# A change to a kernel

A Trainium2 kernel in raw Bass. Each change is traced through the code before it is run; then its result is given, and at the end why.

## The inputs

From the reference program:

~~~python
D_MODEL = 2048
BATCH = 1
SEQ = 256
DEPTH = 2
GRID_W = 64
N_MIXERS = 2
HEAD_DIM = 128
A_HEADS = 16
A_KV_HEADS = 4
ROPE_THETA = 10000.0
A_Q_BLOCK = 128
A_QKV_WIDTH = (A_HEADS + 2 * A_KV_HEADS) * HEAD_DIM
B_GROUPS = ((128, 1), (512, 4), (2048, 16))
B_HEADS_PER_GROUP = 8
B_Q_BLOCK = 64
B_WIDTH = len(B_GROUPS) * B_HEADS_PER_GROUP * HEAD_DIM
B_QKV_WIDTH = 3 * B_WIDTH
REL_BUCKETS = 32
REL_MAX_DISTANCE = 1024
D_FF = 5632
CONV_WIDTH = 3
EPS = 1e-6
NEG_INF = -1e30
N_A_LAYERS = (DEPTH + 1) // 2
N_B_LAYERS = DEPTH // 2
N_MIXERS_2 = 4
GROUP_WIDTH = D_MODEL // N_MIXERS_2
MIX_WIDTH = N_MIXERS_2 * GROUP_WIDTH
N_HEADS = GROUP_WIDTH // HEAD_DIM
Q_BLOCK = 128
RMS_EPS = 1e-6
NEG_INF_2 = -1e30
CMP_LEN = 32
CMP_STRIDE = 16
CMP_HIDDEN = HEAD_DIM
SEL_LEN = 64
SEL_TOPN = 16
WINDOW = 512
FORCED_BONUS = 1e6
MLA_Q_RANK = 384
MLA_KV_RANK = 128
MLA_NOPE = 128
MLA_ROPE = 64
MLA_V = 128
IN_WIDTH = sum(width for _, width in IN_SPLITS)
_drawn_inputs = setup_inputs
def setup_inputs(seed=0):
    out = dict(first_inputs(seed))
    for name, value in second_inputs(seed + 1).items():
        if name != "x":
            out[name + "_2"] = value
    return out
def setup_inputs(seed=0):
    import zlib
    import numpy as np
    out = dict(_drawn_inputs(seed))
    spreads = {}
    factors = {'a_q_gain': 8.0,
     'a_k_gain': 8.0,
     'mix_norm': 6.259,
     'conv_b': 3.063,
     'post_norm_g_2': 2.674,
     'nsa_cmp_pos_k_2': 55.004,
     'nsa_cmp_pos_v_2': 7.559,
     'mla_q_norm_g_2': 8.0,
     'mla_kv_norm_g_2': 8.0}
    for name, (base, spread) in spreads.items():
        noise = np.random.default_rng([zlib.crc32(name.encode()), seed]).standard_normal(out[name].shape)
        drawn = base * np.exp(spread * noise) if base else spread * noise
        out[name] = jnp.asarray(drawn.astype(out[name].dtype))
    for name, factor in factors.items():
        out[name] = (out[name] * factor).astype(out[name].dtype)
    return out
~~~

## The kernel

This version passes the check below. Parts that the changes do not touch are left out, as marked.

~~~python
from contextlib import ExitStack
import concourse.bass as bass
import numpy as np
from concourse import mybir
F32 = mybir.dt.float32
F32R = mybir.dt.float32r
ALU = mybir.AluOpType
ACT = mybir.ActivationFunctionType
AX_X = mybir.AxisListType.X
P = 128
TB = 2
S = TB * P
D = 2048
KT = D // P
FF = 5632
FFC = FF // P
EPS = 1e-6
NEG = -1e30
UNIT = 2048
RAW = 4
SPLIT = 2
AHEAD = 2
A_HEADS, A_KV = 16, 4
B_HEADS, B_GROUPS = 8, 3
H2 = 4
N_CMP = (S - 32) // 16 + 1
SKEW = P * (2 * S + 1)
FFN_PARTS = (16, 16, 12)
GAIN_MIX, GAIN_FFN, GAIN_PRE = 0, 2 * KT, 4 * KT
PARTS = (("sb", 2048, (512,) * 4), ("nsa", 1804, (452, 452, 450, 450)),
         ("fox", 2052, (412, 410, 410, 410, 410)), ("mla", 1088, (364, 364, 360)))
IN_WIDTH = sum(p[1] for p in PARTS)
def weight_units(w):
    units = []
    def rows(m, k0, nk, c0, nc_):
        return m[k0 * P:(k0 + nk) * P, c0:c0 + nc_].rearrange("(k p) n -> p k n", p=P)
    def by_column_group(m, k0, nk, widths):
        c0 = 0
        for wd in widths:
            for k in range(0, nk, 4):
                units.append(rows(m, k0 + k, 4, c0, wd))
            c0 += wd
    def ffn(layer):
        done = 0
        for part in FFN_PARTS:
            for j in range(part // 2):
# ... lines 47 to 53 stand in the diff
    ffn(0)
    for half in range(2):
        for pair in range(2):
            for g in range(B_GROUPS):
                for kind in range(3):
                    c0 = ((g * 3 + kind) * B_HEADS + half * 4 + pair * 2) * P
                    for k in (0, 8):
                        units.append(rows(w["b_w_qkv"][0], k, 8, c0, 256))
        for cg in range(4):
            for g in range(B_GROUPS):
                units.append(rows(w["b_w_o"][0], g * B_HEADS + half * 4, 4, cg * 512, 512))
    ffn(1)
    for layer in range(2):
        c0 = 0
        for _, width, cgs in PARTS:
            by_column_group(w["w_in_2"][layer][:, c0:c0 + width], 0, KT, cgs)
            c0 += width
        by_column_group(w["w_out_2"][layer], 0, KT, (512,) * 4)
    return units
class Core:
    pass
def make_core(nc, w, ctx):
    c = Core()
    c.nc, c.w = nc, w
    c.units = weight_units(w)
    c.u0 = 0
    c.stages = 0
    c.sems = ExitStack()
    def sb(name, shape, dt=F32):
        return ctx.enter_context(nc.sbuf_tensor(name, shape, dt))
    c.bank = [ctx.enter_context(nc.psum_tensor(f"bank{i}", [P, 512], F32)) for i in range(8)]
    c.raw = [sb(f"raw{i}", [P, UNIT]) for i in range(RAW)]
    c.high = [sb(f"high{i}", [P, UNIT], F32R) for i in range(SPLIT)]
    c.low = [sb(f"low{i}", [P, UNIT], F32R) for i in range(SPLIT)]
    c.x = sb("x", [P, TB, D])
    c.hh = sb("h_high", [P, KT, S], F32R)
    c.hl = sb("h_low", [P, KT, S], F32R)
    c.yh = sb("y_high", [P, KT, S], F32R)
    c.yl = sb("y_low", [P, KT, S], F32R)
    c.ident = sb("ident", [P, P])
    c.causal = sb("causal", [P, TB, S])
    c.gain = sb("gain", [P, 6 * KT])
    c.eps = sb("eps", [P, 1])
    c.conv_all = sb("conv", [P, 2 * 4 * 2 * FFC])
    c.conv = [c.conv_all[:, i * 8 * FFC:(i + 1) * 8 * FFC].rearrange("p (a k) -> p a k", a=4) for i in range(2)]
    c.small = [sb(f"small{i}", [P, 68]) for i in range(2)]
    c.arrived = [ctx.enter_context(nc.semaphore(f"w_arrived{i}")) for i in range(RAW)]
    c.w_high = ctx.enter_context(nc.semaphore("w_high"))
    c.w_low = ctx.enter_context(nc.semaphore("w_low"))
    c.preloaded = ctx.enter_context(nc.semaphore("preloaded"))
    c.n_preloads = 0
    c.skewed = ctx.enter_context(nc.semaphore("bias_skewed"))
    c.w_used = ctx.enter_context(nc.semaphore("w_used"))
    return c
def load_unit(c, sp, u, i=0, per=0, src=None):
    if src is None:
        if u >= len(c.units):
            return
        src = c.units[u]
    k, n = src.shape[1], src.shape[2]
    if u >= RAW:
        sp.wait_ge(c.w_low, u - RAW + 1 + i * per)
    dst = c.raw[u % RAW][:, 0:k * n].rearrange("p (k n) -> p k n", k=k)
    sp.dma_start(dst, src).then_inc(c.arrived[u % RAW], 16)
def split_high(c, act, u, i=0, per=0):
    if u >= len(c.units):
        return
    act.wait_ge(c.arrived[u % RAW], 16 * (u // RAW + 1) + i * (per // RAW * 16))
    if u >= SPLIT:
        act.wait_ge(c.w_used, u - SPLIT + 1 + i * per)
    n = c.units[u].shape[1] * c.units[u].shape[2]
    act.activation(c.high[u % SPLIT][:, 0:n], c.raw[u % RAW][:, 0:n], ACT.Copy).then_inc(c.w_high, 1)
def split_low(c, dve, u, i=0, per=0):
    if u >= len(c.units):
        return
    dve.wait_ge(c.w_high, u + 1 + i * per)
    n = c.units[u].shape[1] * c.units[u].shape[2]
    dve.tensor_tensor(c.low[u % SPLIT][:, 0:n], c.raw[u % RAW][:, 0:n],
                      c.high[u % SPLIT][:, 0:n].bitcast(F32), ALU.subtract).then_inc(c.w_low, 1)
def split_view(c, u):
    k, n = c.units[u].shape[1], c.units[u].shape[2]
    return [t[u % SPLIT][:, 0:k * n].rearrange("p (k n) -> p k n", k=k) for t in (c.high, c.low)]
# ... lines 136 to 138 left out
def three(pe, out, lh, ll, rh, rl, start, stop, skip=False):
    pe.matmul(out, lh, rh, start=start, stop=False, skip_group_check=skip)
    pe.matmul(out, lh, rl, start=False, stop=False, skip_group_check=skip)
    return pe.matmul(out, ll, rh, start=False, stop=stop, skip_group_check=skip)
# ... lines 143 to 149 left out
def stage(c):
# ... lines 151 to 153 left out
    def sb(name, shape, dt=F32):
        return st.enter_context(c.nc.sbuf_tensor(tag + name, shape, dt))
    before, c.sems = c.sems, ExitStack()
# ... lines 157 to 161 left out
    def sem(name):
        sems.append(c.sems.enter_context(c.nc.semaphore(tag + name)))
# ... lines 164 to 297 left out
        ins = pe.transpose(bank[0:wd, at:at + n], piece, c.ident[0:n, 0:n])
# ... lines 299 to 309 left out
        self.before, self.scalar, self.vector, self.jobs = None, {}, {}, {}
def token_product(c, lhs, n_groups, per_group, take, row=None, ahead=(), make_side=None):
    st, sb, sem = stage(c)
    u0 = c.u0
    n = n_groups * per_group
    with st:
        taken = sem("taken")
        row_loaded = sem("row_loaded") if row else None
        side = make_side(sb, sem, taken) if make_side else Side()
# ... lines 319 to 327 left out
        def take_group(dve, g):
            dve.wait_ge(c.w_used, u0 + (g + 1) * per_group)
            if row and g == 0:
                dve.wait_ge(row_loaded, 16)
            for t in range(TB):
                take(dve, g, c.bank[2 * (g % 2) + t], t).then_inc(taken, 1)
# ... lines 334 to 354 left out
                    split_high(c, act, u0 + j + AHEAD)
                if j % per_group == 0:
                    side_work(j // per_group - 1)
                take_jobs(group_before(j))
            side_work(n_groups - 1)
            for g in range(first_late, n_groups):
                take_jobs(g)
        @block.vector
        def _(dve):
            chain = Chain(dve, own)
            if side.before:
                side.before(chain)
            def side_work(g, i):
                if g in side.vector and 0 <= i < len(side.vector[g]):
                    if i == 0:
                        dve.wait_ge(taken, 2 * (g + 1))
                    side.vector[g][i](chain)
                left[g] = chain.n
            split_low(c, dve, u0 + 1)
            for j in range(n):
                if j < n - 1:
                    split_low(c, dve, u0 + j + AHEAD)
                side_work(j // per_group - 1, j % per_group - side.wait)
                if j % per_group == per_group - 1:
                    take_group(dve, j // per_group)
            for i in range(len(side.vector.get(n_groups - 1, ()))):
                side_work(n_groups - 1, i)
            left[n_groups - 1] = chain.n
        @block.tensor
        def _(pe):
            def transposes(group):
                for i, (g, job) in enumerate(jobs):
                    if g == group:
                        pe.wait_ge(taken, 2 * (g + 1))
                        if left[g]:
                            pe.wait_ge(own, left[g])
                        if i >= 4:
                            pe.wait_ge(cleared, i - 3)
                        transpose_job(c, pe, job, c.bank[4 + i % 4]).then_inc(turned, 1)
            for g in range(n_groups):
                if g >= 2:
                    pe.wait_ge(taken, 2 * (g - 1))
                for q in range(per_group):
                    u = u0 + g * per_group + q
                    transposes(group_before(g * per_group + q))
                    pe.wait_ge(c.w_low, u + 1)
                    wh, wl = split_view(c, u)
                    cols = wh.shape[2]
                    for t in range(TB):
                        out = c.bank[2 * (g % 2) + t][:, 0:cols]
                        for k in range(4):
                            ah, al = lhs(4 * q + k)
                            ins = three(pe, out, ah[:, t * P:(t + 1) * P], al[:, t * P:(t + 1) * P],
                                        wh[:, k, :], wl[:, k, :], q == 0 and k == 0, q == per_group - 1 and k == 3)
                    ins.then_inc(c.w_used, 1)
            for g in range(first_late, n_groups):
                transposes(g)
    c.u0 += n
def add_to_x(c):
    def take(dve, g, bank, t):
        cols = c.x[:, t, g * 512:(g + 1) * 512]
        return dve.tensor_tensor(cols, bank[:, :], cols, ALU.add)
    return take
def h_chunk(c):
    return lambda k: (c.hh[:, k, :], c.hl[:, k, :])
def y_chunk(c):
    return lambda k: (c.yh[:, k, :], c.yl[:, k, :])
def ffn(c, layer):
    norm_stage(c, GAIN_FFN + layer * KT)
    st, sb, sem = stage(c)
    with st:
        cv = sb("cv", [P, 2, 4, S])
        sg = sb("sg", [P, 2, 2, S])
        centred, conv, silu, gated, rounded, lowered, own, taken = (sem(x) for x in (
            "centred", "conv", "silu", "gated", "rounded", "lowered", "own", "taken"))
        block = st.enter_context(c.nc.Block())
        parts = []
        u = c.u0
        for part in FFN_PARTS:
            parts.append((u, (0 if not parts else parts[-1][1] + parts[-1][2]), part // 2, 4 * len(parts)))
# ... lines 435 to 440 stand in the diff
        @block.sync
        def _(sp):
            for u0, s0, slabs, _ in parts:
                for j in range(4):
                    load_unit(c, sp, u0 + j + RAW)
                with sp.Fori(0, slabs // 2 - 1) as i:
                    for j in range(4, 12):
                        load_unit(c, sp, u0 + j + RAW, i, 8, columns(i * 2 + (j // 4 + 1), (j % 4) // 2, (j % 2) * 8, s0))
                for j in range(4 * (slabs - 1), 6 * slabs):
                    load_unit(c, sp, u0 + j + RAW)
        @block.scalar
        def _(act):
            def centre(n0, s0, i=0):
                par = n0 % 2
                for q in range(4):
                    ch = (q // 2) * FFC + 2 * (s0 + n0) + q % 2
                    act.activation(cv[:, par, q, :], c.bank[2 * par + q // 2][:, (q % 2) * S:(q % 2 + 1) * S],
                                   ACT.Identity, bias=taps[:, 3, bass.ds(i * 2 + ch, 1)],
                                   scale=taps[:, 1, bass.ds(i * 2 + ch, 1)]).then_inc(centred, 1)
            def after(j, u0, s0, n0, i=0):
                if j == 1:
                    act.wait_ge(c.w_used, u0 + 4 * (n0 + 1) + i * 4)
                    centre(n0, s0, i)
                elif j == 2:
                    act.wait_ge(conv, s0 + n0 + 3 + i)
                    g = cv[:, n0 % 2, 0:2, :]
                    act.activation(g, g, ACT.Silu).then_inc(silu, 1)
                elif j == 3:
                    act.wait_ge(gated, s0 + n0 + 1 + i)
                    act.activation(c.yh[:, bass.ds(i * 2 + 2 * n0, 2), :], sg[:, n0 % 2, :, :], ACT.Copy).then_inc(rounded, 1)
            split_high(c, act, parts[0][0] + 1)
            for u0, s0, slabs, g0 in parts:
                for j in range(4):
                    split_high(c, act, u0 + j + AHEAD)
                with act.Fori(0, slabs - 2, 2) as i:
                    for s in (1, 2):
                        for j in range(4):
                            split_high(c, act, u0 + 4 * s + j + AHEAD, i, 4)
                            after(j, u0, s0, s - 1, i)
                for j in range(4):
                    split_high(c, act, u0 + 4 * (slabs - 1) + j + AHEAD)
                    after(j, u0, s0, slabs - 2)
                for j in range(2 * slabs):
                    after(j + 1, u0, s0, slabs - 1)
                    if u0 + 4 * slabs + j + AHEAD <= end:
                        split_high(c, act, u0 + 4 * slabs + j + AHEAD)
        @block.vector
        def _(dve):
            def after(j, u0, s0, n0, i=0):
                par = n0 % 2
                if j == 1:
                    dve.wait_ge(centred, 4 * (s0 + n0 + 1) + i * 4)
                    for tap, src, dst in ((0, slice(0, S - 1), slice(1, S)), (2, slice(1, S), slice(0, S - 1))):
                        for q in range(4):
                            ch = (q // 2) * FFC + 2 * (s0 + n0) + q % 2
                            v = c.bank[2 * par + q // 2][:, (q % 2) * S:(q % 2 + 1) * S]
                            out = cv[:, par, q, dst]
                            if tap:
                                dve.wait_ge(own, 4 * (s0 + n0) + q + 1 + i * 4)
                            ins = dve.scalar_tensor_tensor(out=out, in0=v[:, src], scalar=taps[:, tap, bass.ds(i * 2 + ch, 1)],
                                                           in1=out, op0=ALU.mult, op1=ALU.add)
                            if not tap:
                                ins.then_inc(own, 1)
                    ins.then_inc(conv, 1)
                elif j == 2:
                    dve.wait_ge(silu, s0 + n0 + 1 + i)
                    dve.tensor_tensor(sg[:, par, :, :], cv[:, par, 0:2, :], cv[:, par, 2:4, :], ALU.mult).then_inc(gated, 1)
                elif j == 3:
                    dve.wait_ge(rounded, s0 + n0 + 1 + i)
                    at = bass.ds(i * 2 + 2 * n0, 2)
# ... lines 511 to 518 stand in the diff
            last = None
            dve.sem_inc(conv, 2)
            split_low(c, dve, parts[0][0] + 1)
# ... lines 522 to 529 stand in the diff
                            split_low(c, dve, u0 + 4 * s + j + AHEAD, i, 4)
                            after(j, u0, s0, s - 1, i)
# ... lines 532 to 545 stand in the diff
            def slab(u0, s0, n0, i=0):
                par = n0 % 2
                pe.wait_ge(conv, s0 + n0 + 1 + i)
                for q in range(4):
                    u = u0 + 4 * n0 + q
                    pe.wait_ge(c.w_low, u + 1 + i * 4)
                    wh, wl = split_view(c, u)
                    for m in range(2):
                        out = c.bank[2 * par + q // 2][:, m * S:(m + 1) * S]
                        for k in range(8):
                            kt = (q % 2) * 8 + k
                            ins = three(pe, out, wh[:, k, m * P:(m + 1) * P], wl[:, k, m * P:(m + 1) * P],
                                        c.hh[:, kt, :], c.hl[:, kt, :],
                                        kt == 0 and m == 0, kt == 15 and m == 1, skip=True)
# ... lines 560 to 581 stand in the diff
                    for s in (1, 2):
                        slab(u0, s0, s, i)
                slab(u0, s0, slabs - 1)
                down(u0, s0, slabs, g0)
    c.u0 = u
def turn_stage(c, jobs):
    st, sb, sem = stage(c)
    with st:
        turned, taken = sem("turned"), sem("taken")
        block = st.enter_context(c.nc.Block())
        @block.tensor
        def _(pe):
            for j, job in enumerate(jobs):
                if j >= 8:
                    pe.wait_ge(taken, j - 7)
                transpose_job(c, pe, job, c.bank[j % 8]).then_inc(turned, 1)
        @block.scalar
        def _(act):
            for j, job in enumerate(jobs):
                act.wait_ge(turned, j + 1)
                take_job(act, job, c.bank[j % 8]).then_inc(taken, 1)
def head_pieces(p, t_cols, heads):
    return [p[:, t, t_cols + h * P:t_cols + (h + 1) * P] for h in heads for t in range(TB)]
def attention(c, units, joint=False):
    st, sb, sem = stage(c)
    ns = len(units[0]["segs"])
    nu = len(units)
    nout = ns if joint else 1
    ahead = 1 if ns == 1 else 0
    with st:
        prob = sb("prob", [P, 2, ns, TB, S])
        prob_t = sb("prob_t", [P, 2, ns, TB, S])
        top = sb("top", [P, 2, ns, TB])
        neg = sb("neg", [P, 2, ns, TB])
        tot = sb("tot", [P, 2, ns, TB])
        rec = sb("rec", [P, 2, ns, TB])
        out = sb("out", [P, nout, S])
        scored, masked, exped, weighted, turned, copied, valued, gated, rounded, lowered, joined, own = (sem(x) for x in (
            "scored", "masked", "exped", "weighted", "turned", "copied", "valued", "gated", "rounded", "lowered", "joined", "own"))
        block = st.enter_context(c.nc.Block())
        def s_bank(g):
            return c.bank[g % 3]
        def t_bank(g):
            return c.bank[3 + g % 2]
        def o_bank(n, s):
            return c.bank[5 + s] if joint else c.bank[5 + n % 2]
        @block.tensor
        def _(pe):
            def scores(n):
                for s, seg in enumerate(units[n]["segs"]):
                    g = n * ns + s
                    if g >= 3:
                        pe.wait_ge(masked, g - 2)
                    for qb in range(TB):
                        pairs = seg["score"](qb)
                        for i, (a, b) in enumerate(pairs):
                            ins = pe.matmul(s_bank(g)[:, qb * S:qb * S + seg["keys"]], a, b,
                                            start=i == 0, stop=i == len(pairs) - 1)
                    ins.then_inc(scored, 1)
            def turns(n):
                for s, seg in enumerate(units[n]["segs"]):
                    g = n * ns + s
                    pe.wait_ge(weighted, g + 1)
                    if g >= 2:
                        pe.wait_ge(copied, g - 1)
                    keys = seg["keys"]
                    for kb in range(max(1, keys // P)):
                        k = min(keys, P)
                        for qb in range(TB):
                            ins = pe.transpose(t_bank(g)[0:k, kb * S + qb * P:kb * S + (qb + 1) * P],
                                               prob[:, n % 2, s, qb, kb * P:kb * P + k], c.ident[:, :])
                    ins.then_inc(turned, 1)
            def values(n):
                for s, seg in enumerate(units[n]["segs"]):
                    pe.wait_ge(copied, n * ns + s + 1)
                    if s == 0 and n >= (1 if joint else 2):
                        pe.wait_ge(gated, (n if joint else n - 1) * nout)
                    k, blocks = min(seg["keys"], P), max(1, seg["keys"] // P)
                    for kb in range(blocks):
                        ins = pe.matmul(o_bank(n, s)[:, 0:S], seg["value"](kb), prob_t[0:k, n % 2, s, kb, :],
# ... lines 662 to 675 left out
        def _(dve):
            chain = Chain(dve, own)
            def maxima(n):
# ... lines 679 to 681 left out
                for s, seg in enumerate(units[n]["segs"]):
# ... lines 683 to 698 left out
            def weights(n):
# ... lines 700 to 707 left out
                for s, seg in enumerate(units[n]["segs"]):
# ... lines 709 to 719 left out
            def output(n):
                for s in range(nout):
                    m = n * nout + s
                    dve.wait_ge(valued, m + 1)
                    if m >= nout:
                        dve.wait_ge(lowered, m - nout + 1)
                    src = o_bank(n, s)[:, 0:S]
                    if units[n]["gate"] is None:
                        dve.tensor_copy(out[:, s, :], src).then_inc(gated, 1)
                    else:
                        dve.tensor_tensor(out[:, s, :], src, units[n]["gate"], ALU.mult).then_inc(gated, 1)
            def low(n):
                for s in range(nout):
                    dve.wait_ge(rounded, n * nout + s + 1)
                    kt = units[n]["out"][s]
                    dve.tensor_tensor(c.yl[:, kt, :], out[:, s, :], c.yh[:, kt, :].bitcast(F32),
                                      ALU.subtract).then_inc(lowered, 1)
# ... lines 737 to 746 left out
        def _(act):
            def exps(n):
                b = n % 2
                for s, seg in enumerate(units[n]["segs"]):
# ... lines 751 to 760 left out
            def copies(n):
                for s, seg in enumerate(units[n]["segs"]):
# ... lines 763 to 769 left out
            def high(n):
                for s in range(nout):
                    act.wait_ge(gated, n * nout + s + 1)
                    act.activation(c.yh[:, units[n]["out"][s], :], out[:, s, :], ACT.Copy).then_inc(rounded, 1)
# ... lines 774 to 780 left out
def mixer_a(c, consts):
    nh = A_HEADS + A_KV
    with ExitStack() as outer:
# ... lines 784 to 790 left out
        def take(dve, g, bank, t):
            return dve.tensor_copy(qkv[:, t, g * 512:(g + 1) * 512], bank[:, :])
        def pair(ap, i):
            return ap.rearrange("p (a b f) -> p a b f", a=2, b=2)[:, :, i, :]
        def make_side(sb, sem, taken):
            side = Side(wait=1, lag=5)
            tg = sb("tab_gain", [P, 2, 2, TB, P])
            part = sb("part", [P, 4, P])
# ... lines 799 to 801 left out
            def tables(chain):
                dve = chain.eng
                await_preloads(c, dve)
                for i in range(2):
                    for t in range(TB):
                        dve.tensor_tensor(tg[:, 0, i, t, :], tab[:, 0, t, :], gains[:, i, :], ALU.mult)
                        for b in range(2):
                            ins = dve.tensor_tensor(pair(tg[:, 1, i, t, :], b), pair(tab[:, 1, t, :], b),
                                                    pair(gains[:, i, :], 1 - b), ALU.mult)
                chain.link(ins)
            def rms(g):
                def work(act):
                    act.wait_ge(taken, 2 * (g + 1))
# ... lines 815 to 823 left out
            def rotation(g):
# ... lines 825 to 829 left out
                def partners(chain, t):
                    for b in range(2):
                        ins = chain.eng.tensor_tensor(
                            part[:, :, :].rearrange("p h (a b f) -> p h a b f", a=2, b=2)[:, :, :, b, :],
                            x3[t].rearrange("p h (a b f) -> p h a b f", a=2, b=2)[:, :, :, 1 - b, :],
                            pair(tg[:, 1, i, t, :], b).unsqueeze(1).broadcast_to([P, 4, 2, 32]), ALU.mult)
# ... lines 836 to 839 left out
                def add(chain, t):
                    chain.link(chain.eng.tensor_tensor(x3[t], x3[t], part[:, :, :], ALU.add))
# ... lines 842 to 861 left out
        token_product(c, h_chunk(c), 6, 4, take, make_side=make_side)
# ... lines 863 to 870 left out
def bias_stage(c, consts, scratch):
    st, sb, sem = stage(c)
    with st:
        table = sb("bucket_bias", [33, B_GROUPS * B_HEADS])
        hot = sb("bucket_hot", [33, B_GROUPS, 2 * S])
        rows = sb("bias_rows", [B_HEADS, B_GROUPS, 2 * S])
# ... lines 877 to 879 left out
        def _(sp):
# ... lines 881 to 883 left out
            sp.dma_start(scratch[0].rearrange("(g h) n -> h g n", g=B_GROUPS), rows[:, :, :]).then_inc(stored, 16)
# ... lines 885 to 888 left out
        def _(dve):
            dve.memset(table[32:33, :], 1.0).then_inc(filled, 1)
            for g in range(B_GROUPS):
                dve.wait_ge(product, g + 1)
                dve.tensor_copy(rows[:, g, :], c.bank[g][0:B_HEADS, :]).then_inc(copied, 1)
# ... lines 894 to 900 left out
def b_project(c, scratch, q_t, k_t, v, bias, first_head):
    st, sb, sem = stage(c)
    u0 = c.u0
    slabs = 3 * B_GROUPS
    with st:
        taken, biased = sem("taken"), sem("biased")
        block = st.enter_context(c.nc.Block())
        @block.sync
        def _(sp):
# ... lines 910 to 916 left out
            load_steps(c, sp, 2 * slabs)
            sp.wait_ge(biased, 16 * 2 * B_GROUPS * TB)
        @block.scalar
        def _(act):
            def take(m):
                act.wait_ge(c.w_used, u0 + 2 * (m + 1))
                g, kind = m // 3, m % 3
                bank = c.bank[m % 4][:, :]
                if kind < 2:
                    dst = (q_t, k_t)[kind][:, g, :, :].rearrange("p h q -> p (h q)")
                    act.activation(dst, bank, ACT.Copy, scale=P ** -0.5 if kind == 0 else 1.0).then_inc(taken, 1)
                else:
                    act.activation(v[:, :, g, :], bank.rearrange("p (t n) -> p t n", t=TB), ACT.Copy).then_inc(taken, 1)
            split_high(c, act, u0 + 1)
            for m in range(slabs):
                split_high(c, act, u0 + 2 * m + AHEAD)
                if m < slabs - 1:
                    split_high(c, act, u0 + 2 * m + 1 + AHEAD)
                take(m)
        @block.vector
        def _(dve):
            for j in range(-1, 2 * slabs - 1):
                split_low(c, dve, u0 + j + AHEAD)
        @block.tensor
        def _(pe):
            for m in range(slabs):
                if m >= 4:
                    pe.wait_ge(taken, m - 3)
                for q in range(2):
                    u = u0 + 2 * m + q
                    pe.wait_ge(c.w_low, u + 1)
                    wh, wl = split_view(c, u)
                    for i in range(2):
                        out = c.bank[m % 4][:, i * S:(i + 1) * S]
                        for k in range(8):
                            kt = 8 * q + k
                            if m % 3 < 2:
                                ops = (wh[:, k, i * P:(i + 1) * P], wl[:, k, i * P:(i + 1) * P], c.hh[:, kt, :], c.hl[:, kt, :])
                            else:
                                ops = (c.hh[:, kt, i * P:(i + 1) * P], c.hl[:, kt, i * P:(i + 1) * P], wh[:, k, :], wl[:, k, :])
                            ins = three(pe, out, *ops, kt == 0 and i == 0, kt == 15 and i == 1, skip=True)
                    ins.then_inc(c.w_used, 1)
    c.u0 += 2 * slabs
def mixer_b(c, consts, scratch):
    norm_stage(c, GAIN_MIX + KT)
    outer = ExitStack()
    with outer:
        def sb(name, shape):
            return outer.enter_context(c.nc.sbuf_tensor(name, shape, F32))
# ... lines 966 to 969 left out
        for half in range(2):
            for pair in range(2):
                b_project(c, scratch, q_t, k_t, v, bias, half * 4 + pair * 2)
# ... lines 973 to 976 left out
                attention(c, [dict(segs=[seg(i, g) for g in range(B_GROUPS)], gate=None,
                                   out=[g * 4 + pair * 2 + i for g in range(B_GROUPS)]) for i in range(2)], joint=True)
# ... lines 979 to 1009 left out
def project_part(c, layer, index, p, brow, jobs=(), ahead=(), work=None, lag=2):
# ... lines 1011 to 1013 left out
    def take(dve, g, bank, t):
        a, b = starts[g], starts[g] + groups[g]
        return dve.tensor_tensor(p[:, t, a:b], bank[:, 0:groups[g]], brow[:, a:b], ALU.add)
    def group_of(end):
        return next(g for g in range(len(groups)) if end <= starts[g] + groups[g])
    def make_side(sb, sem, taken):
        side = Side(lag=lag)
        for end, scalar, vector in (work(sb, sem, taken) if work else ()):
# ... lines 1022 to 1025 left out
        for end, job in jobs:
            side.jobs.setdefault(group_of(end), []).append(job)
        return side
    token_product(c, h_chunk(c), len(groups), 4, take, row=(brow[:, :], c.w["b_in_2"][layer, first:first + width]),
# ... lines 1030 to 1035 left out
def rotate(chain, x3, tab, t, heads, width, part):
    dve, hw = chain.eng, width // 2
    for b in range(2):
        o, q = b * hw, (1 - b) * hw
        chain.link(dve.tensor_tensor(part[:, 0:heads, o:o + hw], x3[:, :, q:q + hw],
                                     tab[:, 1, t, o:o + hw].unsqueeze(1).broadcast_to([P, heads, hw]), ALU.mult))
    chain.link(dve.tensor_tensor(x3, x3, tab[:, 0, t, 0:width].unsqueeze(1).broadcast_to([P, heads, width]), ALU.mult))
    chain.link(dve.tensor_tensor(x3, x3, part[:, 0:heads, 0:width], ALU.add))
def stick_breaking(c, q_t, k_t, value, gate_t, strict, out0):
    st, sb, sem = stage(c)
    with st:
# ... lines 1047 to 1083 left out
        def _(act):
# ... lines 1085 to 1099 left out
            def high(h):
                act.wait_ge(gated, h + 1)
                act.activation(c.yh[:, out0 + h, :], out[:, h % 2, :], ACT.Copy).then_inc(rounded, 1)
# ... lines 1103 to 1110 left out
        def _(dve):
# ... lines 1112 to 1129 left out
            def low(h):
                dve.wait_ge(rounded, h + 1)
                dve.tensor_tensor(c.yl[:, out0 + h, :], out[:, h % 2, :], c.yh[:, out0 + h, :].bitcast(F32), ALU.subtract)
# ... lines 1133 to 1141 left out
def scoped(c, outer, tag):
    def sb(name, shape, dt=F32):
        return outer.enter_context(c.nc.sbuf_tensor(f"{tag}_{name}", shape, dt))
# ... lines 1145 to 1156 left out
def compress_stage(c, tok_t, small, comp, cmp_tab, w1k, w1v, w1v_rows, w2):
    st, sb, sem = stage(c)
    with st:
# ... lines 1160 to 1162 left out
        part = c.conv_all[:, nb + 2 * N_CMP:nb + 2 * N_CMP + P].unsqueeze(1)
# ... lines 1164 to 1172 left out
        def _(dve):
# ... lines 1174 to 1183 left out
            for b in range(2):
                o, q = b * 64, (1 - b) * 64
                chain.link(dve.tensor_tensor(part[0:N_CMP, :, o:o + 64], k[:, :, q:q + 64],
                                             cmp_tab[:, 1:2, o:o + 64], ALU.mult))
            chain.link(dve.tensor_tensor(k, k, cmp_tab[:, 0:1, :], ALU.mult))
            chain.link(dve.tensor_tensor(k, k, part[0:N_CMP, :, :], ALU.add))
# ... lines 1190 to 1208 left out
def rotate_stage(c, x3, tab, heads, width):
    st, sb, sem = stage(c)
    with st:
        part = sb("rot_part", [P, heads, width])
# ... lines 1213 to 1215 left out
        def _(dve):
            chain = Chain(dve, own)
            for t in range(TB):
                rotate(chain, x3(t), tab, t, heads, width, part)
def mixer_nsa(c, layer, consts, small):
    with ExitStack() as outer:
# ... lines 1222 to 1237 left out
        def work(sb, sem, taken):
            part = sb("rot_part", [P, 4, P])
            def rotation(col, n, t):
                def vector(chain):
                    if col == 0 and t == 0:
                        await_preloads(c, chain.eng)
                    rotate(chain, heads(col, n)(t), tab, t, n, P, part)
# ... lines 1245 to 1250 left out
            def sigmoid(act):
                act.wait_ge(taken, 2 * 3)
# ... lines 1253 to 1276 left out
def forget_work(c, p, fb, forget):
    def work(sb, sem, taken):
# ... lines 1279 to 1321 left out
def latent_work(c, p, tab):
    spans = ((0, 384), (384, 512))
    def work(sb, sem, taken):
        sq = sb("lat_sq", [P, 384])
        part = sb("rot_part", [P, 1, 64])
# ... lines 1327 to 1337 left out
        def rotary(chain):
            await_preloads(c, chain.eng)
            for t in range(TB):
                rotate(chain, p[:, t, 512:576].unsqueeze(1), tab, t, 1, 64, part)
# ... lines 1342 to 1475 left out
def constants():
# ... lines 1477 to 1489 left out
    rows, cols = tables(t // 64, 32), tables(t % 64, 32)
# ... lines 1491 to 1502 left out
    return {
# ... lines 1504 to 1507 left out
        "a_rope": both_tables(np.concatenate([rows[0], cols[0]], 1), np.concatenate([rows[1], cols[1]], 1)),
# ... lines 1509 to 1531 left out
~~~

## The check

Each version is built for the chip and then run in the instruction-level simulator with its race detector on. The run must end, and the outputs must be finite and agree with the reference within bounds. A version can fail by a data race, a semaphore race, a deadlock, NaN or inf, wrong values, a read of memory that it has not written, or a refusal by the build. The simulator fills memory that was never written with NaN and refuses most reads of bytes that still belong to an earlier tile.

## Change 1, to the kernel above

~~~diff
--- before.py
+++ after.py
@@ -47,7 +47,10 @@
                 for half in range(2):
                     for k in (0, 8):
                         units.append(rows(w["w_up"][layer], k, 8, half * FF + (done + 2 * j) * P, 256))
-            by_column_group(w["w_down"][layer], done, part, (512,) * 4)
+            for pair in range(2):
+                for k in range(0, part, 4):
+                    for cg in range(2):
+                        units.append(rows(w["w_down"][layer], done + k, 4, (2 * pair + cg) * 512, 512))
             done += part
     by_column_group(w["a_w_qkv"][0], 0, KT, (512,) * 6)
     by_column_group(w["a_w_o"][0], 0, KT, (512,) * 4)
@@ -435,6 +438,8 @@
             u += 2 * part + part
         end = u
         taps = c.conv[layer]
+        def final_unit(slabs, g):
+            return (g // 2) * slabs + slabs - 2 + g % 2
         def columns(n, half, k, s0):
             return c.w["w_up"][layer][k * P:(k + 8) * P, bass.ds((n + s0) * 256 + half * FF, 256)]\
                 .rearrange("(k p) n -> p k n", p=P)
@@ -511,8 +516,7 @@
                     dve.tensor_tensor(c.yl[:, at, :], sg[:, par, :, :], c.yh[:, at, :].bitcast(F32),
                                       ALU.subtract).then_inc(lowered, 1)
             def take(u0, slabs, g):
-                per = slabs // 2
-                dve.wait_ge(c.w_used, u0 + 4 * slabs + (g + 1) * per)
+                dve.wait_ge(c.w_used, u0 + 4 * slabs + final_unit(slabs, g) + 1)
                 for t in range(TB):
                     cols = c.x[:, t, g * 512:(g + 1) * 512]
                     dve.tensor_tensor(cols, c.bank[4 + 2 * (g % 2) + t][:, :], cols, ALU.add).then_inc(taken, 1)
@@ -522,8 +526,8 @@
             for u0, s0, slabs, g0 in parts:
                 for j in range(4):
                     split_low(c, dve, u0 + j + AHEAD)
-                    if j == 1 and last:
-                        take(*last, 3)
+                    if j < 2 and last:
+                        take(*last, 2 + j)
                 with dve.Fori(0, slabs - 2, 2) as i:
                     for s in (1, 2):
                         for j in range(4):
@@ -532,14 +536,15 @@
                 for j in range(4):
                     split_low(c, dve, u0 + 4 * (slabs - 1) + j + AHEAD)
                     after(j, u0, s0, slabs - 2)
-                per = slabs // 2
                 for j in range(2 * slabs):
                     after(j + 1, u0, s0, slabs - 1)
                     if u0 + 4 * slabs + j + AHEAD <= end:
                         split_low(c, dve, u0 + 4 * slabs + j + AHEAD)
-                    if j >= per and j % per == 1:
-                        take(u0, slabs, j // per - 1)
+                    for g in range(2):
+                        if j == final_unit(slabs, g) + 2:
+                            take(u0, slabs, g)
                 last = (u0, slabs)
+            take(*last, 2)
             take(*last, 3)
         @block.tensor
         def _(pe):
@@ -560,22 +565,23 @@
                     ins.then_inc(c.w_used, 1)
             def down(u0, s0, slabs, g0):
                 per = slabs // 2
-                for g in range(4):
-                    if g0 + g >= 2:
-                        pe.wait_ge(taken, 2 * (g0 + g - 1))
+                for pair in range(2):
                     for q in range(per):
-                        u = u0 + 4 * slabs + g * per + q
-                        pe.wait_ge(c.w_low, u + 1)
-                        if g == 0:
-                            pe.wait_ge(lowered, s0 + 2 * (q + 1))
-                        wh, wl = split_view(c, u)
-                        for t in range(TB):
-                            out = c.bank[4 + 2 * (g % 2) + t][:, :]
-                            for k in range(4):
-                                ins = three(pe, out, c.yh[:, 4 * q + k, t * P:(t + 1) * P],
-                                            c.yl[:, 4 * q + k, t * P:(t + 1) * P], wh[:, k, :], wl[:, k, :],
-                                            q == 0 and k == 0, q == per - 1 and k == 3)
-                        ins.then_inc(c.w_used, 1)
+                        for g in (2 * pair, 2 * pair + 1):
+                            if q == 0 and g0 + g >= 2:
+                                pe.wait_ge(taken, 2 * (g0 + g - 1))
+                            u = u0 + 4 * slabs + pair * 2 * per + 2 * q + g % 2
+                            pe.wait_ge(c.w_low, u + 1)
+                            if g == 0:
+                                pe.wait_ge(lowered, s0 + 2 * (q + 1))
+                            wh, wl = split_view(c, u)
+                            for t in range(TB):
+                                out = c.bank[4 + 2 * (g % 2) + t][:, :]
+                                for k in range(4):
+                                    ins = three(pe, out, c.yh[:, 4 * q + k, t * P:(t + 1) * P],
+                                                c.yl[:, 4 * q + k, t * P:(t + 1) * P], wh[:, k, :], wl[:, k, :],
+                                                q == 0 and k == 0, q == per - 1 and k == 3)
+                            ins.then_inc(c.w_used, 1)
             for u0, s0, slabs, g0 in parts:
                 slab(u0, s0, 0)
                 with pe.Fori(0, slabs - 2, 2) as i:
~~~

### Trace

1. The hunks in order.
 - `weight_units`: the `w_down` units are reordered. They go by pair of column groups, then k block, then the two groups of the pair. Each is `[P, 4, 512]`, 2048 columns.
 - `final_unit(slabs, g)`: new index helper; no memory.
 - `take` on the vector queue: its `w_used` wait now uses `final_unit`; it still reads banks 4..7, updates `c.x` and increments `taken`.
 - Start of a part on the vector queue: groups 2 and 3 of the previous part are taken at j = 0 and j = 1, where only group 3 was taken at j = 1.
 - Down loop on the vector queue: groups 0 and 1 are taken at j = `final_unit` + 2; group 2 is taken after the last part too.
 - `down` on the tensor queue: loops pair, q, g; banks 4..7, the `taken`, `w_low` and `lowered` waits, and `w_used`.

2. Unit order against consumer. `FFN_PARTS` gives slabs 8, 8, 6 and per 4, 4, 3. For part = 16 each pair lists k = 0, 4, 8, 12 with cg 0 and 1, so 8 units per pair and 16 in all. PE uses `u0 + 4 * slabs + pair * 2 * per + 2 * q + g % 2`. Pair 0, q 0 gives offsets 0, 1; q 3 gives 6, 7; pair 1, q 0 gives 8, 9; q 3 gives 14, 15. For part = 12 the offsets run 0..5 and 6..11. Unit k block 4q matches `c.yh[:, 4 * q + k, ...]`, and the column `(2 * pair + cg) * 512` matches group g. The total is still 4 * per, so `u += 2 * part + part` (48 = 32 + 16) stays right. This closes.

3. Does `final_unit` name the last unit of a group? With slabs = 8: g 0 gives 6, g 1 gives 7, g 2 gives 14, g 3 gives 15. These are the q = 3 units found in step 2. With slabs = 6 it gives 4, 5, 10, 11, also right. `take` therefore waits until its whole bank pair is accumulated.

4. Banks and accumulation. In pair 0, group 0 writes banks 4 and 5 and group 1 writes 6 and 7, interleaved by unit. Could one group's start flag clear the other's bits? The Trainium skill's PSUM page bounds the clear to the bank containing the output, over the written quadrants. Each open group has its own bank per t, and `q == 0 and k == 0` starts each bank once. No clash.

5. `lowered`. Only g = 0 waits, with `pe.wait_ge(lowered, s0 + 2 * (q + 1))`. In pair 0, g = 1 follows g = 0 of the same q on the same queue, so its yh/yl chunks are covered. Pair 1 comes after all of pair 0. At q = 3 the count needed is s0 + 8, which comes from `after(3)` of the last slab at vector j = 2. The `split_low` calls before it reach offset 4 and need offset 2 used, which has q = 1 and needs only s0 + 4. No circle there.

6. Bank reuse between pairs. Group 2 reuses banks 4 and 5, so PE executes `if q == 0 and g0 + g >= 2: pe.wait_ge(taken, 2 * (g0 + g - 1))`. For the first part g0 = 0, so g = 2 waits for `taken` >= 2, that is both increments of group 0's `take`. This wait stands before offset 8 for slabs = 8. The question is whether the vector queue reaches that `take` without needing offset 8 itself.

7. The numbers for layer 0, part 0. Mixer A uses 6·4 + 4·4 = 40 units, so u0 = 40, and the first down unit is 40 + 32 = 72. Group 0 uses units 72, 74, 76, 78, group 1 uses 73, 75, 77, 79, and group 2 begins at unit 80.
 - Vector j = 7: `split_low(81)` waits for `w_high` >= 82. The scalar queue's `split_high(81)` waits `c.w_used` >= 81 − 2 + 1 = 80. Units 0..79 can all finish, so this goes through.
 - Vector j = 8: the body first calls `split_low(c, dve, u0 + 4 * slabs + j + AHEAD)`, unit 82, and only afterwards tests `j == final_unit(slabs, 0) + 2`, 8 == 8, for group 0's take.
 - `split_low(82)`: `dve.wait_ge(c.w_high, u + 1)`, so `w_high` >= 83.
 - Scalar `split_high(82)`: `act.wait_ge(c.w_used, u - SPLIT + 1)`, so `w_used` >= 81, meaning unit 80 has been used.
 - PE at unit 80: waits `taken` >= 2 while `w_used` is 80 and `taken` is 0.

8. Can anything break the circle? `taken` is incremented only in `take`. At the start of this part `last` is None, so no earlier take ran. The printed pre-increment is `dve.sem_inc(conv, 2)`, on another semaphore. The scalar queue's own order is `after(j + 1)` then `split_high`, with nothing that touches `taken`. The vector queue cannot move the take ahead of the blocked `split_low`: its waits are executed in program order, and the PSUM page of the Trainium skill calls the VectorE queue strict FIFO. Unit 82 shares slot 82 % 2 = 0 with unit 80, so `split_high(82)` really needs unit 80 gone. The circle is vector → scalar → tensor → vector.

9. Comparison with the version before. There group 0 ended at offset 3 and was taken at j = 5, after `split_low` of offset 7, which needs offset 5 used, while group 2 started at offset 8. Group 1 was taken at j = 9 and group 3 started at offset 12. That slack was real. In the new order group 2 starts only two units after group 0's last one, at offset 6 + 2, exactly the offset the preceding `split_low` requires. The same holds for group 1: taken at j = 9 after `split_low(83)`, which needs unit 81, which waits for group 1's take.

10. Remaining places. The takes at j = 0 and 1 of the next part follow `split_low` of u0 + 2 and u0 + 3, which need slab units in banks 0 and 1, so no `taken` wait is involved. Group 4 waits for `taken` >= 6, supplied by groups 0..2. After the last part both takes are issued. These would close, but they come after the stop.

11. Weighing. Indices, banks, starts and `lowered` agree, and no earlier fault was found in the printed lines. The circle of step 7 depends on no timing: it is met in the first down projection of the first FFN, on every schedule. The forecast is a deadlock, with PE waiting on `taken` >= 2, the scalar queue on `w_used` >= 81 and the vector queue on `w_high` >= 83.

Verdict before the run: it deadlocks (chance of passing: 3 in 100).

### Result

The version deadlocked.

~~~text
DeadlockException: Deadlock detected!
simulate(): machine quiescent with 18 timeline(s) still parked — deadlock:
  core 0 I-2845: parked on SemWait { wait: SyncWait { sync_type: semaphore, id: 105, ant_name: Some("w_low"), wait_mode: sem_ge_imm, wait_value: Some(83), wait_reg: None }, receive_overhead_ns: 0 }
  core 0 I-3372: parked on SemWait { wait: SyncWait { sync_type: semaphore, id: 108, ant_name: Some("w_used"), wait_mode: sem_ge_imm, wait_value: Some(81), wait_reg: None }, receive_overhead_ns: 8 }
  core 0 I-4232: parked on SemWait { wait: SyncWait { sync_type: semaphore, id: 104, ant_name: Some("w_high"), wait_mode: sem_ge_imm, wait_value: Some(83), wait_reg: None }, receive_overhead_ns: 7 }
[cut]
~~~

## Trying a fix

Step 7 found this circle, and step 9 its twin for group 1. The message shows `w_low` 83, `w_used` 81 and `w_high` 83 parked; the tensor queue's own line is likely cut. The repair has to put each `take` ahead of the `split_low` that depends on it.

~~~diff
--- before.py
+++ after.py
@@ -539,9 +539,9 @@
                 for j in range(2 * slabs):
                     after(j + 1, u0, s0, slabs - 1)
-                    if u0 + 4 * slabs + j + AHEAD <= end:
-                        split_low(c, dve, u0 + 4 * slabs + j + AHEAD)
                     for g in range(2):
                         if j == final_unit(slabs, g) + 2:
                             take(u0, slabs, g)
+                    if u0 + 4 * slabs + j + AHEAD <= end:
+                        split_low(c, dve, u0 + 4 * slabs + j + AHEAD)
                 last = (u0, slabs)
             take(*last, 2)
~~~

At j = 8 the take needs `w_used` >= 79, and units 72 to 79 were all split by then. It raises `taken` to 2, so unit 80 runs before `split_low(82)` needs it; j = 9 does the same for units 81 and 83. With six slabs the takes fall at j = 6 and 7, before offsets 8 and 9. No count changes. The risk left is a later fault that the stop hid; steps 2 to 5 and 10 hold. Chance of passing: 93 in 100.

The patched version passed the check.

The run confirms that the circle is gone and that no later fault that the check can see hid behind it; the patched version was not run on a chip. The patch cures the fault by issue order alone. In part 0 both takes find their `w_used` counts, 79 and 80, already met: `split_low(81)` at j = 7 has waited, through `split_high(81)`, for `w_used` >= 80. So no order beyond the needed one is added. The interleaved unit order stays whole.

## Why change 1 failed

The deciding rule is the one that step 8 rests on: each queue executes its waits in program order. What protected these lines before the change was distance between a group's last unit and the first unit that reused its banks, as step 9 counts it; the interleaving shortened that distance. A chip would hang too (not run), since no printed line supplies `taken` otherwise.

The trace in hindsight. The forecast was right, by the true cause, and step 7 decided it.

Step 5 is false in "reach offset 4 and need offset 2 used": `after(j + 1, ...)` precedes `split_low` at j = 2, so the earlier calls reach offset 3 and need offset 1, with q = 0 and `lowered` s0 + 2. No circle either way.

Step 10 is false in "slab units in banks 0 and 1": units u0 and u0 + 1 have `q // 2` = 0, so bank 0 alone. The sentence of the try that steps 2 to 5 and 10 hold is therefore too wide: of steps 5 and 10 the conclusions hold, but not these two phrases.

The patched version, which leaves the unit order and `down` as change 1 made them, settles the doubts of steps 2 to 5 by passing. Step 7's u0 = 40 takes its 4·4 from `weight_units`, since the lines of `mixer_a` that consume those units are left out; the failing run's counts agree with it.

To carry over. When a change reorders the units of accumulation groups that share double-buffered weights, recount each bank reuse: where one queue issues both the drain and a look-ahead split that needs the first unit of the bank's next group to be used, the drain must come first.
